# A change to a kernel

A Trainium2 kernel in Tile. Each change is traced through the code before it is run; then its result is given, and at the end why.

## The inputs

From the reference program:

~~~python
D_MODEL = 1024
BATCH = 1
SEQ = 1024
DEPTH = 1
HEAD_DIM = 64
N_Q_HEADS = 8
N_KV_HEADS = 2
Q_REP = N_Q_HEADS // N_KV_HEADS
ATTN_WIDTH = N_Q_HEADS * HEAD_DIM
KV_WIDTH = N_KV_HEADS * HEAD_DIM
WINDOW = 128
ATTN_BLOCK = 128
N_GMLP_GROUPS = 8
GMLP_WIDTH = D_MODEL - ATTN_WIDTH
GMLP_GROUP_DIM = GMLP_WIDTH // N_GMLP_GROUPS
CHUNK = 128
MIX_WIDTH = ATTN_WIDTH + GMLP_WIDTH
IN_WIDTH = ATTN_WIDTH + 2 * KV_WIDTH + 2 * GMLP_WIDTH
N_EXPERTS = 32
TOP_K = 4
D_FF = D_MODEL
SWIGLU_LIMIT = 7.0
SWIGLU_ALPHA = 1.702
MOE_BLOCK = 128
LN_EPS = 1e-5
DEEPNORM_ALPHA = (2.0 * DEPTH) ** 0.25
DEEPNORM_BETA = (8.0 * DEPTH) ** -0.25
NEG_INF = -1e30
kernel_name = "hybrid_swa_sink_gmlp_moe_deepnorm"
~~~

The reference program's inputs, by name, type and shape:

~~~text
x: float32 [1, 1024, 1024]
w_in: float32 [1, 1024, 1792]
b_in: float32 [1, 1792]
sinks: float32 [1, 8]
ln_v_g: float32 [1, 512]
ln_v_b: float32 [1, 512]
w_spatial: float32 [1, 8, 128, 128]
b_spatial: float32 [1, 8, 128]
w_out: float32 [1, 1024, 1024]
b_out: float32 [1, 1024]
ln1_g: float32 [1, 1024]
ln1_b: float32 [1, 1024]
w_router: float32 [1, 1024, 32]
b_router: float32 [1, 32]
w_gate: float32 [1, 32, 1024, 1024]
b_gate: float32 [1, 32, 1024]
w_up: float32 [1, 32, 1024, 1024]
b_up: float32 [1, 32, 1024]
w_down: float32 [1, 32, 1024, 1024]
b_down: float32 [1, 32, 1024]
ln2_g: float32 [1, 1024]
ln2_b: float32 [1, 1024]
~~~

## The kernel

This version passes the check below. Parts that the changes do not touch are left out, as marked.

~~~python
import math
from contextlib import ExitStack
import concourse.bass as bass
import concourse.tile as tile
from concourse import mybir
from concourse._compat import with_exitstack
F32 = mybir.dt.float32
F32R = mybir.dt.float32r
F16 = mybir.dt.float16
I32 = mybir.dt.int32
AF = mybir.ActivationFunctionType
OP = mybir.AluOpType
AX = mybir.AxisListType
PSUM = bass.MemoryType.PSUM
DRAM = bass.MemoryType.DRAM
S, D, NB = 1024, 1024, 8
# ... lines 17 to 21 left out
NE = 32
# ... lines 23 to 25 left out
CAP = [256, 244, 216, 204, 192, 186, 180, 172, 164, 160, 154, 150, 148, 144, 140, 136,
# ... lines 27 to 42 left out
CAP = [CAP[r] for r in ORDER]
NFL = NE * 12
def whole(m):
    return (m + 15) // 16 * 16
class Layer:
    def __init__(self, tc, ctx, a):
        self.tc, self.nc, self.a = tc, tc.nc, a
        self.base = ctx.enter_context(tc.tile_pool(name="base", bufs=1))
        self.dram = ctx.enter_context(tc.tile_pool(name="dram", bufs=1, space=DRAM))
    def consts(self):
# ... lines 53 to 78 left out
        nc.gpsimd.tensor_scalar(self.dummy[:, 1:2], self.dummy[:, 0:1], -1.0, None, op0=OP.mult)
# ... lines 80 to 114 left out
    def mixer(self):
# ... lines 116 to 123 left out
        with ExitStack() as right:
            def pool(n):
                return right.enter_context(tc.tile_pool(name=n, bufs=1, side="right"))
            self.pl = pool("pl")
            with ExitStack() as main:
                self.px, self.pwt = (main.enter_context(tc.tile_pool(name=n, bufs=1, side="right")) for n in ("px", "pwt"))
                raw = ExitStack()
                self.prw = raw.enter_context(tc.tile_pool(name="prw", bufs=1, side="right"))
                self.project(raw)
        self.pb = self.left.enter_context(tc.tile_pool(name="pb", bufs=1))
# ... lines 134 to 137 left out
    def project(self, raw):
        tc, nc, a = self.tc, self.nc, self.a
        px, pl, pwt, prw, ps = self.px, self.pl, self.pwt, self.prw, self.ps
# ... lines 141 to 151 left out
        def split_w(n):
            t = RW.pop(n)
# ... lines 154 to 160 left out
            W.setdefault(units[n][0], []).append((wh, wl))
# ... lines 162 to 170 left out
        def t_mm(i):
            h = seq[i][0]
            (wh, wl), = W.pop(i)
            pt = ps.tile([128, 512], F32, name="psp", bufs=2)
# ... lines 175 to 179 left out
        def t_out(i, pt):
# ... lines 181 to 183 left out
            if pc[0] == "q":
                nc.scalar.activation(self.q[:, c, hs], pt, AF.Identity, bias=self.bT[:, c:c + 1])
            elif pc == "k":
                for z in range(2):
                    zs = slice(64 * z, 64 * z + 64)
                    nc.vector.tensor_scalar(self.kbd[zs, z, hs], pt[zs], self.bT[zs, c:c + 1], None, op0=OP.add)
            elif pc == "v":
                vt = pl.tile([128, 4, 128], F32, name="vt", bufs=1)
                nc.scalar.activation(vt.rearrange("p a b -> p (a b)"), pt, AF.Identity, bias=self.bT[:, c:c + 1])
                def back():
                    pv = ps.tile([128, 4, 128], F32, name="pst", bufs=2)
                    for t in range(4):
                        nc.tensor.transpose(pv[:, t], vt[:, t], self.iden)
                    nc.vector.tensor_copy(self.v[:, 4 * h:4 * h + 4], pv)
                slots.setdefault(i + 1, []).append(back)
            else:
                nc.scalar.activation(self.u[:, c - 6, hs], pt, AF.Gelu_apprx_tanh, bias=self.bT[:, c:c + 1])
        def m_block(i, t, w):
            h, pc = seq[i]
            b, n = 4 * h + t, int(pc[1])
            pm = ps.tile([128, 512], F32, name="psp", bufs=2)
            ts = slice(128 * t, 128 * t + 128)
            for k in range(8):
                wh, wl = w[k // 4]
                nc.tensor.matmul(pm[:, :256], xh[h, k][:, ts], wh[:, k % 4], start=(k == 0), stop=False)
                nc.tensor.matmul(pm[:, :256], xl[h, k][:, ts], wh[:, k % 4], start=False, stop=False)
                nc.tensor.matmul(pm[:, :256], xh[h, k][:, ts], wl[:, k % 4], start=False, stop=(k == 7))
            g = self.g[:, b, 256 * n:256 * n + 256]
            nc.vector.tensor_add(g, pm[:, :256], self.bvg[:, 256 * n:256 * n + 256])
# ... lines 213 to 216 left out
        def ln1(b):
# ... lines 218 to 221 left out
            nc.vector.tensor_reduce(st[:, 0], g, axis=AX.X, op=OP.add)
            nc.vector.tensor_scalar(st[:, 1], st[:, 0], 1.0 / 64, None, op0=OP.mult)
            nc.vector.tensor_sub(g, g, bc(st[:, 1]))
            nc.scalar.activation(sq, g, AF.Square)
        def ln2(b):
            g, st, sq = LN[b]
            nc.vector.tensor_reduce(st[:, 2], sq, axis=AX.X, op=OP.add)
            nc.vector.tensor_scalar(st[:, 2], st[:, 2], 1.0 / 64, EPS, op0=OP.mult, op1=OP.add)
            nc.gpsimd.tensor_tensor(st[:, 3], st[:, 2], self.mhalf, op=OP.pow)
        def ln3(b):
            g, st, sq = LN.pop(b)
# ... lines 233 to 236 left out
        slots = {}
        def later(i, f, *x):
            slots.setdefault(i, []).append(lambda: f(*x))
# ... lines 240 to 272 left out
        for i, (h, pc) in enumerate(seq):
# ... lines 274 to 279 left out
            else:
                w = W.pop(i)
# ... lines 282 to 299 left out
            for f in slots.pop(i, []):
# ... lines 301 to 319 left out
    def stages(self):
        nc, a, p, ps = self.nc, self.a, self.pk, self.ps
# ... lines 322 to 331 left out
        def scores_mm(b, c):
            k0 = max(b - 1, 0) * 128
            nk = 256 if b else 128
            pp = PS[b, c] = ps.tile([128, 2, 256], F32, name="psc", bufs=2)
            nc.tensor.matmul(pp[:, :, :nk], self.q[:, c, 128 * b:128 * b + 128], self.kbd[:, :, k0:k0 + nk],
                             start=True, stop=True)
        def scores_max(b, c):
# ... lines 339 to 344 left out
            s, st, pp = P[b], ST[b], PS.pop((b, c))
            for z in range(2):
                i = 2 * c + z
                nc.vector.tensor_tensor_reduce(out=s[:, c, z, :nk], in0=pp[:, z, :nk], in1=m0, scale=0.125,
                                               scalar=self.sink[:, i:i + 1], op0=OP.add, op1=OP.max,
                                               accum_out=st[:, 0, i:i + 1])
        def exps(b):
            nk = 256 if b else 128
            s, st = P[b], ST[b]
            nc.vector.tensor_scalar(st[:, 1], st[:, 0], -1.0, None, op0=OP.mult)
            nc.vector.tensor_add(st[:, 2], self.sink, st[:, 1])
            for i in range(8):
                nc.scalar.activation(s[:, i // 2, i % 2, :nk], s[:, i // 2, i % 2, :nk], AF.Exp, bias=st[:, 1, i:i + 1],
                                     accum_out=st[:, 3, i:i + 1])
            nc.scalar.activation(st[:, 2], st[:, 2], AF.Exp)
        def weigh(b):
            nk = 256 if b else 128
            s, st = P[b], ST.pop(b)
            nc.vector.tensor_add(st[:, 4], st[:, 3], st[:, 2])
            nc.vector.reciprocal(st[:, 4], st[:, 4])
            for i in range(8):
                nc.vector.tensor_scalar(s[:, i // 2, i % 2, :nk], s[:, i // 2, i % 2, :nk], st[:, 4, i:i + 1], None,
                                        op0=OP.mult)
        def turn(b):
            s = P.pop(b)
            for i, kb in blocks(b):
                for z in range(2):
                    pp = ps.tile([128, 4, 128], F32, name="pst", bufs=2)
# ... lines 373 to 375 left out
                    nc.scalar.copy(t, pp)
# ... lines 377 to 380 left out
        def attend_mm(b):
            mh, ml = mixed(b)
            po = PS[b] = ps.tile([128, 4, 128], F32, name="pso", bufs=2)
            n = len(blocks(b))
            for i, kb in blocks(b):
                for z in range(2):
                    nc.tensor.matmul(po[64 * z:64 * z + 64], self.v[:, kb, 64 * z:64 * z + 64], PT.pop((b, i, z)),
                                     start=(i == 0), stop=(i == n - 1))
            nc.scalar.copy(mh[:, 0:4], po)
        def attend_ml(b):
            mh, ml = MX[b]
            nc.vector.tensor_sub(ml[:, 0:4], PS.pop(b), mh[:, 0:4].bitcast(F32))
        def gate(b):
            mh, ml = mixed(b)
            pg = ps.tile([128, 4, 128], F32, name="pso", bufs=2)
# ... lines 396 to 404 left out
        def gate_cp(b):
            mh, ml = mixed(b)
            sg = PS.pop((b, "g"))
            nc.scalar.copy(mh[:, 4:8], sg)
            nc.vector.tensor_sub(ml[:, 4:8], sg, mh[:, 4:8].bitcast(F32))
        for f in (scores_mm, scores_max, exps, gate_cp, weigh, turn, attend_mm, attend_ml, gate):
            setattr(self, f.__name__, f)
    def start_out(self):
        tc, nc, a = self.tc, self.nc, self.a
        pt = self.pt = self.left.enter_context(tc.tile_pool(name="pt", bufs=1))
# ... lines 415 to 424 left out
    def weights(self):
# ... lines 426 to 428 left out
        def wo_split(m):
            w = self.wo[m]
            n, cs = m // 4, slice(128 * (m % 4), 128 * (m % 4) + 128)
            nc.scalar.activation(woh[n][:, :, cs], w, AF.Copy)
            nc.vector.tensor_sub(wol[n][:, :, cs], w, woh[n][:, :, cs].bitcast(F32))
            if m < 3:
                self.wo.append(self.wo_piece(m + 5))
# ... lines 436 to 442 left out
    def blocks(self):
        nc, a = self.nc, self.a
        pb, pt, ps = self.pb, self.pt, self.ps
# ... lines 446 to 448 left out
        l1g = self.row(pb, "ln1_g", D)
        l1b = self.row(pb, "ln1_b", D)
# ... lines 451 to 453 left out
        H, PO, HT, PL, TK, P3, HI = {}, {}, {}, {}, {}, {}, {}
# ... lines 455 to 458 left out
        def out_mm(b, n, ks=(4, 5, 6, 7, 0, 1, 2, 3)):
            mh, ml = MX[b]
            if 4 in ks:
                PO[b, n] = ps.tile([128, 512], F32, name="psp", bufs=2)
# ... lines 463 to 467 left out
        def out_add(b, n):
            x = XB[b]
            cs = slice(512 * n, 512 * n + 512)
            nc.vector.tensor_add(x[:, cs], PO.pop((b, n)), x[:, cs])
            if n == 0:
                HT[b] = pb.tile([128, 2, 6], F32, name="bn", bufs=2), pb.tile([128, 4], F32, name="mv", bufs=2)
            nc.vector.bn_stats(HT[b][0][:, n], x[:, cs])
            if n:
                self.scale1(*HT[b])
# ... lines 477 to 491 stand in the diff
                if b == NB - 2:
                    nc.vector.tensor_mul(x, x, l1g)
                nc.vector.tensor_add(x, x, l1b)
# ... lines 495 to 502 stand in the diff
        def norm3a(b):
            hi = HI[b] = pt.tile([128, 2, D], F16, name="t4k", bufs=3)
            nc.scalar.activation(hi[:, 0], XB[b], AF.Copy, scale=HS)
        def norm3b(b, keep=True):
            h, hi = XB[b], HI.pop(b)
            nc.vector.scalar_tensor_tensor(hi[:, 1], h, HS, hi[:, 0], op0=OP.mult, op1=OP.subtract,
                                           accum_out=self.FH[:, b:b + 1])
            nc.sync.dma_start(self.htab[128 * b:128 * b + 128], hi.rearrange("p a d -> p (a d)"))
            if keep:
                keep_h(b)
        def keep_h(b):
            h = XB[b]
            rows = slice(128 * b, 128 * b + 128)
            nc.sync.dma_start(self.h32[rows], h)
            ha = pt.tile([128, D], F32, name="t4k", bufs=3)
            if b < NB - 2:
                nc.gpsimd.tensor_scalar(ha, h, ALPHA, None, op0=OP.mult)
            else:
                nc.scalar.mul(ha, h, ALPHA)
            nc.sync.dma_start(self.acc[rows], ha)
        def route1(b, ns=(0, 1)):
# ... lines 524 to 527 left out
            for n in ns:
                pp = ps.tile([128, 4, 128], F32, name="psc", bufs=2)
# ... lines 530 to 532 left out
                nc.scalar.copy(hT[:, 4 * n:4 * n + 4], pp)
        def route2(b):
            hT = H.pop(b)
            pp = PL[b] = ps.tile([128, 512], F32, name="pst", bufs=2)
# ... lines 537 to 547 left out
        def route3a(b):
            p2 = ps.tile([128, 512], F32, name="psc", bufs=2)
            nc.tensor.matmul(p2[:, :32], PL.pop(b), self.i4, start=True, stop=True)
# ... lines 551 to 555 left out
            nc.gpsimd.tensor_scalar(gt[:, 32:33], t8[:, 0:1], -1.0, None, op0=OP.mult)
            TK[b] = gt, t8, lg
        def route3b(b):
            gt, t8, lg = TK[b]
            nc.scalar.activation(gt[:, 0:32], lg, AF.Exp, bias=gt[:, 32:33])
            nc.scalar.activation(gt[:, 36:40], t8[:, 0:4], AF.Exp, bias=gt[:, 32:33], accum_out=gt[:, 33:34])
# ... lines 562 to 571 left out
        def route4a(b):
            mk = self.M[:, b]
            p3 = P3[b] = ps.tile([128, 512], F32, name="pst", bufs=2)
# ... lines 575 to 579 left out
        def route4p(b):
# ... lines 581 to 583 left out
            nc.vector.scalar_tensor_tensor(sk[:, 0:32], P3.pop(b)[:, :32], 1.0, self.M[:, b], op0=OP.add, op1=OP.mult)
        def route4g(b):
# ... lines 586 to 588 left out
            nc.vector.scalar_tensor_tensor(gt[:, 0:32], gt[:, 0:32], gt[:, 34:35], self.M[:, b], op0=OP.mult, op1=OP.mult)
            nc.vector.tensor_copy(sk[:, 32:64], gt[:, 0:32])
            nc.vector.tensor_sub(gt[:, 0:32], gt[:, 0:32], sk[:, 32:64])
            nc.vector.tensor_scalar(sk[:, 64:96], gt[:, 0:32], G2S, None, op0=OP.mult)
        def early_p(b):
            sk = TK[b][1]
            nc.vector.tensor_tensor(self.prod[:, 0], sk[:, None, 0:32].to_broadcast([128, 2, NE]), self.SR, op=OP.mult)
            nc.vector.tensor_reduce(self.PE[:, b], self.prod[:, 0], axis=AX.X, op=OP.max)
        def route5(b):
            p4 = ps.tile([128, 1024], F16, name="pst", bufs=2)
            nc.tensor.transpose(p4[:96, :128], TK.pop(b), self.iden16)
# ... lines 600 to 606 left out
        for b in range(NB - 1):
# ... lines 608 to 612 left out
            do(norm1, b - 1)
# ... lines 614 to 667 left out
        norm1(b - 1)
# ... lines 669 to 676 left out
        self.places(0, b - 2)
        out_mm(b, 1, (0, 1, 2, 3))
        route1(b - 1)
        self.out.close()
        self.open_more()
        self.loads()
# ... lines 683 to 694 stand in the diff
        norm3a(b)
# ... lines 696 to 709 stand in the diff
        self.places(b - 1, b)
        self.hi(0, 1)
        route4p(b)
        early_p(b)
        self.places(b, b + 1)
        self.rows()
        self.lo(0, 0)
# ... lines 717 to 723 stand in the diff
        for i in (b - 2, b - 1, b):
            route5(i)
        self.loads()
    def open_raw(self):
        p = self.praw = self.held.enter_context(self.tc.tile_pool(name="praw", bufs=1, side="right"))
        nc = self.nc
# ... lines 730 to 739 left out
        self.FL = p.tile([128, NFL], F32, name="FL")
# ... lines 741 to 744 left out
        pv = self.ps.tile([128, 512], F32, name="pst", bufs=2)
        for j in range(2):
            nc.tensor.matmul(pv[:, NE * j:NE * j + NE], self.sel[:32, 0, j:j + 1].to_broadcast([32, 128]), self.iden16[:32, :NE],
                             start=True, stop=True)
        nc.vector.tensor_copy(self.SR, pv[:, :2 * NE].rearrange("p (a e) -> p a e", e=NE))
        self.loads()
    def open_more(self):
# ... lines 752 to 754 left out
        self.XT = [p.tile([128, 2 * D], F16, name=f"xg{i}") for i in range(2)]
        self.nxg = 0
    def choose1(self, b):
        nc = self.nc
        pr = self.pr = self.ps.tile([128, 512], F32, name="pso", bufs=2)
        nc.tensor.matmul(pr[:96, :NE], self.ones16[:, :96], self.cum[:, b], start=True, stop=True)
        for g in range(3):
            nc.tensor.matmul(pr[32 * g:32 * g + 32, 64:65], self.cum[:, b], self.ones16[:, 0:1], start=True, stop=True,
                             tile_position=(0, 32 * g))
    def choose2(self):
        nc, p, pr = self.nc, self.pk, self.pr
# ... lines 766 to 768 left out
        nc.vector.tensor_copy(row, pr[:96, :NE])
        nc.vector.tensor_copy(w[:, 0:1], pr[:96, 64:65])
        nc.vector.scalar_tensor_tensor(eq, row, w[:, 0:1], self.tri, op0=OP.is_equal, op1=OP.mult)
        nc.vector.scalar_tensor_tensor(eq, row, w[:, 0:1], eq, op0=OP.is_gt, op1=OP.add, accum_out=w[:, 1:2])
# ... lines 773 to 778 left out
    def chosen(self):
        nc, p, ps = self.nc, self.base, self.ps
        w, sel = self.chw, self.sel
        pe = ps.tile([128, 512], F32, name="pso", bufs=2)
# ... lines 783 to 785 left out
        nc.vector.scalar_tensor_tensor(w[:32, 2:3], sel[:32, 0, 1:2], -1.0, sel[:32, 0, 0:1], op0=OP.mult, op1=OP.add)
        self.bump = p.tile([32, 3, NE], F16, name="bump")
        for g in range(3):
            nc.vector.tensor_scalar(self.bump[:, g], self.iden[:32, :NE], w[:32, 2:3], 2048.0, op0=OP.mult, op1=OP.mult)
    def ahead(self, b0, b1):
        nc, n = self.nc, b1 - b0
        pv = self.ps.tile([128, 4, 128], F32, name="pso", bufs=2)
        for i in range(n):
            nc.tensor.matmul(pv[:, i // 4, 8 * (i % 4):8 * (i % 4) + 6], self.TS[:, b0 + i],
                             self.sel.rearrange("p a e -> p (a e)"), start=True, stop=True)
        for i in range(0, n, 4):
            m = min(4, n - i)
            v = pv[:, i // 4, :8 * m].rearrange("p (b q) -> p b q", q=8)
# ... lines 799 to 808 left out
    def rows(self):
        nc = self.nc
        ways = []
        for j, o in ((0, 0), (0, 128), (1, 0)):
            ways.append((j, o, min(whole(CAP[j]) - o, 128), self.ps.tile([128, 512], F32, name="pso" if j == 0 else "psc", bufs=2)))
# ... lines 814 to 816 left out
                if b == 0:
                    nc.tensor.matmul(pt[:m, 0:2], self.iden16[:, :m], self.dum16, start=True, stop=False)
                nc.tensor.matmul(pt[:m, 0:2], self.OHE[:, b, c:c + m], self.V[:, b, 0], start=False, stop=(b == NB - 1))
        for j, o, m, pt in ways:
            t = self.praw.tile([128, 4], F32, name="ixf", bufs=4)
            ix = self.IDX[j, o] = self.praw.tile([128, 1], I32, name="ix", bufs=16)
            nc.vector.tensor_copy(t[:m, 0:2], pt[:m, 0:2])
# ... lines 824 to 830 stand in the diff
            for b in range(NB):
                self.nc.tensor.matmul(pt[:m, 4 * i:4 * i + 4].rearrange("p (a c) -> p a c", c=2), self.OHE[:, b, c:c + m],
                                      self.cols(b, j), start=(b == 0), stop=(b == NB - 1))
        for i, (j, o, m) in enumerate(ways):
            self.weight(j, o, m, pt[:, 4 * i:4 * i + 4])
    def weight(self, j, o, m, src):
        nc, p = self.nc, self.praw
        t = p.tile([128, 4], F32, name="ixf", bufs=4)
        nc.scalar.copy(t[:m, 2:3], src[:m, 2:3])
        gw = self.GW[j, o] = p.tile([128, 1], F32, name="gw", bufs=16)
        nc.scalar.activation(gw[:m], src[:m, 3:4], AF.Identity, scale=1.0 / G2S, bias=t[:m, 2:3])
    def index(self, j, o, m, src):
# ... lines 843 to 845 left out
        nc.scalar.activation(t[:m, 0:1], src[:m, 0:1], AF.Identity, bias=self.dummy[:m, 0:1])
        nc.scalar.activation(ix[:m], src[:m, 1:2], AF.Identity, scale=self.dummy[:m, 1:2], bias=t[:m, 0:1])
    def gather(self, j, o, m, x=None):
        if x is None:
            x = self.XT[self.nxg % 4]
# ... lines 851 to 854 left out
    def hi(self, i, z):
        if z == 0:
            self.W[i] = self.WT[self.nth[i] % 3]
        self.nc.scalar.activation(self.W[i][:, 0, 4 * z:4 * z + 4], self.RAW[i, z], AF.Copy, scale=WS)
    def lo(self, i, z):
        t = self.W[i][:, :, 4 * z:4 * z + 4]
        self.nc.vector.scalar_tensor_tensor(t[:, 1], self.RAW.pop((i, z)), WS, t[:, 0], op0=OP.mult, op1=OP.subtract,
                                            accum_out=self.FL[:, self.nfl:self.nfl + 1])
        self.nfl += 1
    def plan(self):
        pieces, at = self.pieces, self.at = [], {}
# ... lines 866 to 871 stand in the diff
                if t % 2:
                    seq += prev[t // 2:t // 2 + 1]
        s, e = NE - 2, NE - 1
        seq += [("g", s, 0), ("d", s - 2, 0), ("u", s, 0), ("d", s - 2, 1), ("g", s, 1), ("d", s - 1, 0), ("u", s, 1),
                ("d", s - 1, 1), ("g", e, 0), ("d", s, 0), ("d", s, 1), ("u", e, 0), ("g", e, 1), ("u", e, 1), None,
                ("d", e, 0), ("d", e, 1)]
        for pc in seq:
            if pc:
                at[pc] = len(pieces)
            pieces.append(pc or (None, 0, 0))
# ... lines 882 to 888 left out
    def loads(self, most=NFL):
        nc, a, E, BI = self.nc, self.a, self.E, self.BI
        end = len(self.halves)
        while self.summed and end <= self.nld < min(self.nfl + len(self.RW), end + NB // 2):
            v = self.nld - end
            w = self.RW[RING[(self.nld - 4) % 7]].rearrange("p (t a) c -> p t (a c)", t=2)
            nc.sync.dma_start(w, self.acc[256 * v:256 * v + 256].rearrange("(t p) c -> p t c", t=2))
            self.X += [w[:, t] for t in range(2)]
            self.nld += 1
        while self.nld < min(self.nfl + len(self.RW), end, most):
            i, z = self.halves[self.nld]
            kind, j, hf = self.pieces[i]
            if j not in E:
                src = self.early[0:1, j:j + 1] if j < 2 else self.slot_e[0:1, j:j + 1]
                E[j] = nc.sync.value_load(src, min_val=0, max_val=NE - 1)
                BI[j] = self.praw.tile([128, 24], F32, name="bi", bufs=6)
                nc.sync.dma_start(BI[j], a["b_e"][bass.ds(E[j], 1)].rearrange("o p c -> p (o c)"))
            w = self.RAW[i, z] = self.RW[self.nld if self.nld < 4 else RING[(self.nld - 4) % 7]]
            nc.sync.dma_start(w, a["w_" + kind][bass.ds(E[j], 1), hf, :, 4 * z:4 * z + 4].rearrange("o p k c -> p (o k) c"))
            self.nld += 1
    def rank(self):
        nc, p, ps = self.nc, self.pm, self.psm
        self.PP = p.tile([128, NB, NE], F16, name="PP")
        w = p.tile([96, 8], F32, name="rkw")
        row = p.tile([128, NE], F32, name="crow")
# ... lines 914 to 920 stand in the diff
        nc.tensor.matmul(pr[:96, 64:65], self.bump.rearrange("p a e -> p (a e)"), self.ones16[:32, 0:1], start=False, stop=True)
        nc.tensor.matmul(pr[:32, 65:66], tot[:, 0], self.ones16[:, 0:1], start=True, stop=True)
        nc.vector.tensor_copy(row, pr[:, :NE])
        nc.vector.tensor_copy(w[:, 0:1], pr[:96, 64:65])
        eq = p.tile([96, NE], F32, name="eq")
        nc.vector.scalar_tensor_tensor(eq, row[:96], w[:, 0:1], self.tri, op0=OP.is_equal, op1=OP.mult)
        nc.vector.scalar_tensor_tensor(eq, row[:96], w[:, 0:1], eq, op0=OP.is_gt, op1=OP.add,
                                       accum_out=w[:, 1:2])
        perm = p.tile([96, 96], F16, name="perm")
        nc.vector.tensor_scalar(perm, self.ibd, w[:, 1:2], None, op0=OP.is_equal)
# ... lines 931 to 937 stand in the diff
        nc.vector.tensor_copy(self.slot_e, pe[0:1, 0:32])
        self.slot_c = p.tile([1, NE], F32, name="slot_c")
        nc.vector.tensor_copy(self.slot_c, pe[0:1, 32:64])
# ... lines 941 to 947 stand in the diff
            for i in range(2):
                nc.scalar.copy(self.V[:, 4 * g:4 * g + 4, 1:, i], pv[:, :, 32 + 32 * i:64 + 32 * i])
    def moe(self):
        tc, nc, a, pm, ps, pmm = self.tc, self.nc, self.a, self.pw, self.psm, self.pm
        IDX, GW, XG, W = self.IDX, self.GW, self.XG, self.W
        XT, HID, YT = {}, {}, {}
        self.XT += [pm.tile([128, 2 * D], F16, name=f"xg{i}") for i in range(2, 4)]
# ... lines 955 to 960 left out
        def onehot(j):
            n = wide(j)
            oh = OH[j] = pm.tile([128, NB, n], F16, name="oh", bufs=1)
            nc.vector.tensor_tensor(oh, self.iota1[:, None, :n].to_broadcast([128, NB, n]),
                                    self.PP[:, :, j:j + 1].to_broadcast([128, NB, n]), op=OP.is_equal)
        def rows_of(j):
            oh = OH.pop(j)
            pt = ps.tile([128, 512], F32, name="pt", bufs=2)
            for i, (o, m) in enumerate(subs(j)):
                m = whole(m)
                p4 = PT[j, o] = pt[:, 4 * i:4 * i + 4]
                for b in range(NB):
                    nc.tensor.matmul(p4[:m].rearrange("p (a c) -> p a c", c=2), oh[:, b, o:o + m], self.cols(b, j), start=(b == 0), stop=(b == NB - 1))
        def index(j):
            for o, m in subs(j):
                src, m = PT.pop((j, o)), whole(m)
# ... lines 977 to 981 left out
        XP = {}
        def xpose(j, o, m):
            if o == 0:
                XT[j] = pm.tile([128, 2, 8, CAP[j]], F16, name=f"xt{j % 2}", bufs=1)
            x = XG.pop((j, o))
            for z in range(2):
                pt = XP[j, o, z] = ps.tile([128, 8, 128], F16, name="pt", bufs=2)
                for k in range(8):
                    nc.tensor.transpose(pt[:, k, :m], x[:m, z * D + 128 * k:z * D + 128 * k + 128],
# ... lines 991 to 997 stand in the diff
            n = 3 * ks[0]
            for k in range(*ks):
                for wz, xz in ((0, 0), (0, 1), (1, 0)):
                    nc.tensor.matmul(out, w[:, wz, k, 128 * fc:128 * fc + 128], x[:, xz, k], start=(n == 0), stop=(n == 23))
                    n += 1
        def bc(t, c0, nf, n):
            return t[:, c0:c0 + nf, None].to_broadcast([128, nf, n])
        def groups(j):
            nf = 4 if CAP[j] <= 128 and j < NE - 1 else 2
            return [(f, nf) for f in range(0, 4, nf)]
        def multiply(i):
            kind, j, hf = pieces[i]
            n = CAP[j]
            w = W.pop(i)
            x = (HID if kind == "d" else XT)[j]
            for f, nf in groups(j):
                pt = ps.tile([128, 512], F32, name="p" + kind, bufs=2)
                pt = PG[kind, j, hf, f] = pt[:, :nf * n].rearrange("p (f n) -> p f n", n=n)
                if (kind, j, hf) != ("d", NE - 1, 0):
                    for q in range(nf):
                        mm(pt[:, q], w, x, f + q)
            if (kind, j, hf) == ("d", NE - 1, 0):
                for q in range(2):
                    for ks in ((0, 4), (4, 8)):
                        for f, nf in groups(j):
                            mm(PG[kind, j, hf, f][:, q], w, x, f + q, ks)
        GV, UV = {}, {}
        def evac(k, out, src, bi, c, nf, n):
            if k == "g":
                for q in range(nf):
                    nc.scalar.activation(out[:, q], src[:, q], AF.Identity, scale=1.0 / (HS * WS), bias=bi[:, c + q:c + q + 1])
            else:
                nc.vector.scalar_tensor_tensor(out, src, 1.0 / (HS * WS), bc(bi, c, nf, n), op0=OP.mult, op1=OP.add)
        def tmp(nm, n, nf):
            return pm.tile([128, 512], F32, name=nm, bufs=2)[:, :nf * n].rearrange("p (f n) -> p f n", n=n)
        def gate1(j, hf, f, nf):
            n, c = CAP[j], 4 * hf + f
            gv = GV[j, c] = tmp("gv", n, nf)
            evac("g", gv, PG.pop(("g", j, hf, f)), BI[j], c, nf, n)
            nc.vector.tensor_scalar(gv, gv, LIMIT, None, op0=OP.min)
        def gate2(j, c):
            nc.scalar.activation(GV[j, c], GV[j, c], AF.Gelu_apprx_sigmoid)
        def glu1(j, hf, f, nf):
            n, c = CAP[j], 4 * hf + f
            if c == 0:
                HID[j] = pm.tile([128, 2, 8, n], F16, name=f"hid{j % 2}", bufs=2)
            uv = UV[j, c] = tmp("uv", n, nf)
            evac("u", uv, PG.pop(("u", j, hf, f)), BI[j], 8 + c, nf, n)
            nc.vector.tensor_scalar(uv, uv, LIMIT, -LIMIT, op0=OP.min, op1=OP.max)
        def glu3(j, c):
            nc.vector.scalar_tensor_tensor(UV[j, c], UV[j, c], 1.0, GV[j, c], op0=OP.add, op1=OP.mult)
        def glu4(j, c, nf):
            nc.scalar.activation(HID[j][:, 0, c:c + nf], UV[j, c], AF.Copy, scale=ZS)
        def glu5(j, c, nf):
            h = HID[j][:, :, c:c + nf]
            nc.vector.scalar_tensor_tensor(h[:, 1], UV[j, c], ZS, h[:, 0], op0=OP.mult, op1=OP.subtract)
        def down(j, hf, f, nf):
            n = CAP[j]
            c = 4 * hf + f
            if c == 0:
                YT[j] = pm.tile([128, 8, wide(j)], F32, name="yt", bufs=1)
                if wide(j) > n:
                    nc.gpsimd.memset(YT[j][:, :, n:], 0.0)
            nc.vector.scalar_tensor_tensor(YT[j][:, c:c + nf, :n], PG.pop(("d", j, hf, f)), 1.0 / (ZS * WS),
                                           bc(BI[j], 16 + c, nf, n), op0=OP.mult, op1=OP.add)
        YP = {}
        def turn(j, o, m):
            m = whole(m)
            for g in range(2):
                pt = YP[j, o, g] = ps.tile([128, 4, 128], F32, name="pt", bufs=2)
                for i in range(4):
                    nc.tensor.transpose(pt[:m, i], YT[j][:, 4 * g + i, o:o + m], self.iden)
        def combine(j, o, m):
            m = whole(m)
            y = pm.tile([128, D], F32, name="y", bufs=2)
            for g in range(2):
                nc.scalar.activation(y[:m, 512 * g:512 * g + 512], YP.pop((j, o, g))[:m].rearrange("p a b -> p (a b)"),
                                     AF.Copy, scale=GW[j, o][:m])
            nc.gpsimd.indirect_dma_start(out=self.acc, out_offset=bass.IndirectOffsetOnAxis(ap=IDX[j, o][:m], axis=0),
                                         in_=y[:m], in_offset=None, compute_op=OP.add)
        TL = NE - 1
        def last1(j):
            m = whole(CAP[j])
            y = self.yl = pm.tile([128, D], F32, name="y", bufs=2)
            for g in range(2):
                cs = slice(512 * g, 512 * g + 512)
                nc.scalar.activation(y[:m, cs], YP.pop((j, 0, g))[:m].rearrange("p a b -> p (a b)"),
                                     AF.Copy, scale=GW[j, 0][:m])
                nc.vector.tensor_add(self.xl[:m, cs], self.xl[:m, cs], y[:m, cs])
        def last2(j):
            m = whole(CAP[j])
            self.sums(self.xl[:m], self.fmv[:m, :, NB], self.junk[:m])
            nc.gpsimd.indirect_dma_start(out=self.acc, out_offset=bass.IndirectOffsetOnAxis(ap=IDX[j, 0][:m], axis=0),
                                         in_=self.yl[:m], in_offset=None, compute_op=OP.add)
        def last3(j):
            m = whole(CAP[j])
            x, mv = self.xl, self.fmv[:, :, NB]
            for g in range(2):
                cs = slice(512 * g, 512 * g + 512)
                nc.vector.scalar_tensor_tensor(x[:m, cs], x[:m, cs], mv[:m, 0:1], self.l2g[:m, cs], op0=OP.add, op1=OP.mult)
                nc.vector.scalar_tensor_tensor(x[:m, cs], x[:m, cs], mv[:m, 2:3], self.l2b[:m, cs], op0=OP.mult, op1=OP.add)
            nc.gpsimd.indirect_dma_start(out=a["out"], out_offset=bass.IndirectOffsetOnAxis(ap=IDX[j, 0][:m], axis=0),
                                         in_=x[:m], in_offset=None)
        n = len(pieces)
        ev = {}
        for j in range(NE):
# ... lines 1104 to 1114 stand in the diff
                for f in (turn, combine):
                    ev.setdefault((at["d", j, 1] + 2 + q, f.__name__), []).append((f, (j, o, m)))
        def run(i, *names):
            for nm in names:
                for f, x in ev.pop((i, nm), []):
                    f(*x)
        rank = self.rank()
        next(rank)
        for i in range(-4, n + 4):
            run(i, "index", "turn", "xpose")
# ... lines 1125 to 1133 stand in the diff
            gr = groups(j)
            sp = [(i + LA, z) for z in range(2)] if 1 < i + LA < n and pieces[i + LA][0] else []
            def each(k, fn, *x):
                if kind == k:
                    for f, nf in gr:
                        fn(*[{"j": j, "hf": hf, "f": f, "nf": nf, "c": 4 * hf + f}[q] for q in x])
            for st in SEQ["last" if (kind, j, hf) == ("u", NE - 1, 1) else kind]:
# ... lines 1141 to 1143 left out
                elif st == "l0" or st == "l1":
                    for x in sp[int(st[1]):int(st[1]) + 1]:
                        lo(*x)
                elif st == "g1":
                    each("g", gate1, "j", "hf", "f", "nf")
                elif st == "g2":
                    each("g", gate2, "j", "c")
                elif st == "u1":
                    each("u", glu1, "j", "hf", "f", "nf")
                elif st == "u3":
                    each("u", glu3, "j", "c")
                elif st == "u4":
                    each("u", glu4, "j", "c", "nf")
                elif st == "u5":
                    each("u", glu5, "j", "c", "nf")
                elif st == "d1":
                    each("d", down, "j", "hf", "f", "nf")
                else:
# ... lines 1162 to 1169 stand in the diff
                self.fmv = pmm.tile([128, 4, NB + 1], F32, name="fmv")
                self.xl, self.junk = (x.bitcast(F32) for x in self.XT[2:])
            if i == n - 5:
                self.summed = True
                m = whole(CAP[TL])
                nc.gpsimd.indirect_dma_start(out=self.xl[:m], out_offset=None, in_=self.acc,
                                             in_offset=bass.IndirectOffsetOnAxis(ap=IDX[TL, 0][:m], axis=0))
            self.loads()
# ... lines 1178 to 1183 left out
        assert not ev
    def sums(self, x, mv, junk):
        nc, m = self.nc, x.shape[0]
        nc.scalar.activation(junk, x, AF.Copy, accum_out=mv[:, 3:4])
        nc.scalar.mul(mv[:, 0:1], mv[:, 3:4], -1.0 / D)
        nc.scalar.activation(junk, x, AF.Square, bias=mv[:, 0:1], accum_out=mv[:, 1:2])
        nc.gpsimd.tensor_scalar(mv[:, 1:2], mv[:, 1:2], 1.0 / D, EPS, op0=OP.mult, op1=OP.add)
        nc.gpsimd.tensor_tensor(mv[:, 2:3], mv[:, 1:2], self.mhalf[:m, 0:1], op=OP.pow)
    def first_norm(self, f, b):
        nc, a = self.nc, self.a
        x, mv = self.X[b], self.fmv[:, :, b]
        if f == "s":
            self.sums(x, mv, self.junk)
        else:
            nc.vector.scalar_tensor_tensor(x, x, mv[:, 0:1], self.l2g, op0=OP.add, op1=OP.mult)
            nc.vector.scalar_tensor_tensor(x, x, mv[:, 2:3], self.l2b, op0=OP.mult, op1=OP.add)
            nc.sync.dma_start(a["out"][128 * b:128 * b + 128], x)
    def flags(self, pm):
        nc = self.nc
        bad = pm.tile([128, NFL + NB], F32, name="bad")
        nc.vector.tensor_scalar(bad[:, :NFL], self.FL, 0.0, 0.0, op0=OP.mult, op1=OP.not_equal)
        nc.vector.tensor_scalar(bad[:, NFL:], self.FH, 0.0, 0.0, op0=OP.mult, op1=OP.not_equal)
        bs = pm.tile([128, 1], F16, name="bads")
        nc.vector.tensor_reduce(bs, bad, axis=AX.X, op=OP.max)
        pt = self.psm.tile([128, 512], F32, name="pt", bufs=2)
        nc.tensor.matmul(pt[:, 0:1], self.ones16, bs, start=True, stop=True)
        self.ok = pm.tile([128, 1], F32, name="okf")
        nc.vector.tensor_scalar(self.ok, pt[:, 0:1], 0.5, None, op0=OP.is_lt)
        self.flag = pm.tile([1, 4], I32, name="flag")
        most = pm.tile([1, 1], F32, name="most")
        nc.vector.tensor_scalar(self.over[:, NE:], self.ok[0:1], -1.0, 1.0, op0=OP.mult, op1=OP.add)
# ... lines 1215 to 1217 left out
    def rescue(self):
        tc, nc, a, pm = self.tc, self.nc, self.a, self.pm
        flag, ok = self.flag, self.ok
        some = nc.values_load(flag[0:1, 0:1], min_val=0, max_val=S)
        with tc.If(some > 0):
            with tc.tile_pool(name="rq", bufs=1) as p, tc.tile_pool(name="psq2", bufs=1, space=PSUM) as ps:
# ... lines 1224 to 1227 left out
                nc.vector.tensor_scalar(first, first, ok, None, op0=OP.mult)
# ... lines 1229 to 1243 left out
                with tc.If(allr > 0):
                    for b in range(NB):
                        x = p.tile([128, D], F32, name="x", bufs=2)
                        nc.sync.dma_start(x, self.h32[128 * b:128 * b + 128])
                        nc.vector.tensor_scalar(x, x, ALPHA, None, op0=OP.mult)
                        nc.sync.dma_start(self.acc[128 * b:128 * b + 128], x)
                nk = nc.values_load(which[0:1, 0:1], min_val=0, max_val=NE * NB)
                with tc.For_i(0, nk, 1):
                    nc.vector.tensor_scalar(step, nb, cur[:, 0:1], None, op0=OP.is_le)
                    nc.vector.tensor_reduce(cur[:, 1:2], step, axis=AX.X, op=OP.add)
                    nc.vector.tensor_copy(which[:, 1:2], cur[:, 1:2])
                    nc.vector.tensor_scalar(cur[:, 0:1], cur[:, 0:1], 1.0, None, op0=OP.add)
                    j = nc.values_load(which[0:1, 1:2], min_val=0, max_val=NE - 1)
                    self.block(p, ps, j, first[:, bass.ds(j, 1)])
                self.norm_rows(*(p.tile([128, D], F32, name=n) for n in ("l2g", "l2b")))
                with tc.tile_pool(name="pf", bufs=1) as self.pf:
                    self.final()
    def block(self, p, ps, j, past):
# ... lines 1262 to 1267 left out
        at = p.tile([128, 1], F32, name="at")
# ... lines 1269 to 1273 left out
        nc.vector.tensor_scalar(io, self.iota1[:, :128], at, None, op0=OP.add)
        nc.vector.tensor_scalar(past, at, 128.0, None, op0=OP.add)
        oh = p.tile([128, NB, 128], F16, name="oh")
        for b in range(NB):
            nc.vector.tensor_scalar(oh[:, b], io, pj[:, b:b + 1], None, op0=OP.is_equal)
        pt = ps.tile([128, 512], F32, name="pa", bufs=1)
        for b in range(NB):
            nc.tensor.matmul(pt[:, :4], oh[:, b], vj[:, b], start=(b == 0), stop=(b == NB - 1))
# ... lines 1282 to 1284 left out
        nc.vector.scalar_tensor_tensor(t[:, 0:1], t[:, 1:2], self.dummy[:, 1:2], t[:, 0:1], op0=OP.mult, op1=OP.add)
        nc.vector.tensor_scalar(ix, t[:, 0:1], self.dummy[:, 0:1], None, op0=OP.add)
        gw = p.tile([128, 1], F32, name="gw")
        nc.vector.scalar_tensor_tensor(gw, t[:, 3:4], 1.0 / G2S, t[:, 2:3], op0=OP.mult, op1=OP.add)
# ... lines 1289 to 1291 left out
        def turn(src, name):
            dst = p.tile([128, NB, 128], F32, name=name)
            for g in range(2):
                pp = ps.tile([128, 4, 128], F32, name="pb", bufs=2)
# ... lines 1296 to 1299 left out
        def product(kind, hf, rhs, name):
            w = p.tile([128, 8, 512], F32, name="w", bufs=2)
            nc.sync.dma_start(w, a["w_" + kind][bass.ds(e, 1), hf].rearrange("o p k c -> p (o k) c"))
            pp = ps.tile([128, 4, 128], F32, name=name, bufs=1)
# ... lines 1304 to 1311 left out
        for hf in range(2):
            pg = product("g", hf, xT, "pg")
            pu = product("u", hf, xT, "pu")
            gv = p.tile([128, 4, 128], F32, name="gv")
            uv = p.tile([128, 4, 128], F32, name="uv")
            nc.vector.tensor_add(gv, pg, bc(4 * hf))
            nc.vector.tensor_scalar(gv, gv, LIMIT, None, op0=OP.min)
            nc.scalar.activation(gv, gv, AF.Gelu_apprx_sigmoid)
            nc.vector.tensor_add(uv, pu, bc(8 + 4 * hf))
            nc.vector.tensor_scalar(uv, uv, LIMIT, -LIMIT, op0=OP.min, op1=OP.max)
            nc.vector.scalar_tensor_tensor(hid[:, 4 * hf:4 * hf + 4], uv, 1.0, gv, op0=OP.add, op1=OP.mult)
        yt = p.tile([128, 8, 128], F32, name="yt")
        for hf in range(2):
            py = product("d", hf, hid, "pg")
            nc.vector.tensor_add(yt[:, 4 * hf:4 * hf + 4], py, bc(16 + 4 * hf))
        y = turn(lambda i: yt[:, i], "yr")
        nc.vector.tensor_scalar(y, y, gw, None, op0=OP.mult)
        nc.gpsimd.indirect_dma_start(out=self.acc, out_offset=bass.IndirectOffsetOnAxis(ap=ix, axis=0),
                                     in_=y.rearrange("p a b -> p (a b)"), in_offset=None, compute_op=OP.add)
# ... lines 1331 to 1335 left out
    def final(self):
# ... lines 1337 to 1339 left out
        mv = p.tile([128, 4, NB], F32, name="mv")
        def col(k, b):
            return mv[:, k, b:b + 1]
        def stats(b):
            for n in range(2):
                nc.vector.bn_stats(st[:, b, n], x[b][:, 512 * n:512 * n + 512])
            nc.vector.bn_aggr(mv[:, 0:2, b], st[:, b])
            nc.vector.tensor_scalar(col(1, b), col(1, b), EPS, None, op0=OP.add)
            nc.gpsimd.tensor_tensor(col(2, b), col(1, b), self.mhalf[:, 0:1], op=OP.pow)
        def scale(b):
            if b in self.BY_DVE:
                nc.vector.scalar_tensor_tensor(x[b], x[b], col(0, b), self.l2g, op0=OP.subtract, op1=OP.mult)
                nc.vector.scalar_tensor_tensor(x[b], x[b], col(2, b), self.l2b, op0=OP.mult, op1=OP.add)
            else:
                nc.vector.tensor_scalar(col(3, b), col(0, b), col(2, b), -1.0, op0=OP.mult, op1=OP.mult)
                nc.scalar.activation(x[b], x[b], AF.Identity, scale=col(2, b), bias=col(3, b))
# ... lines 1356 to 1358 left out
        def add(b):
# ... lines 1360 to 1364 left out
        for i in range(NB + 3):
            for f, d in ((stats, 0), (scale, 1), (mul, 2), (add, 3)):
                if 0 <= i - d < NB:
                    f(i - d)
    def scale1(self, st, mv):
        nc = self.nc
        nc.vector.bn_aggr(mv[:, 0:2], st)
        nc.vector.tensor_scalar(mv[:, 1:2], mv[:, 1:2], EPS, None, op0=OP.add)
        nc.gpsimd.tensor_tensor(mv[:, 2:3], mv[:, 1:2], self.mhalf[:, 0:1], op=OP.pow)
    def scale2(self, mv):
        self.nc.vector.tensor_scalar(mv[:, 3:4], mv[:, 0:1], mv[:, 2:3], -1.0, op0=OP.mult, op1=OP.mult)
    def run(self):
        tc = self.tc
        with tc.manual_schedule():
# ... lines 1379 to 1381 left out
            self.keep = self.held.enter_context(tc.tile_pool(name="keep", bufs=1, side="right"))
            with ExitStack() as self.left:
                self.pk = self.left.enter_context(tc.tile_pool(name="pk", bufs=1))
                self.ps = self.left.enter_context(tc.tile_pool(name="psx", bufs=1, space=PSUM))
                self.mixer()
            with tc.tile_pool(name="pm", bufs=1) as self.pm:
                with tc.tile_pool(name="pw", bufs=1) as self.pw, tc.tile_pool(name="psm", bufs=1, space=PSUM) as self.psm:
# ... lines 1389 to 1394 left out
def lay(x, w_in, b_in, sinks, ln_v_g, ln_v_b, w_spatial, b_spatial, w_out, b_out, ln1_g, ln1_b, w_router, b_router, w_gate, b_gate,
# ... lines 1396 to 1420 left out
    bias = np.stack([b_gate[0], b_up[0], b_down[0]], 1).reshape(NE, 24, 128)
    d["b_e"] = c(bias.transpose(0, 2, 1))
    slots = np.full((3, 32, 3, NE), -1.0, np.float32)
# ... lines 1424 to 1441 left out
~~~

## The check

Each version is built for the chip and then run in the instruction-level simulator with its race detector on. The run must end, and the outputs must be finite and agree with the reference within bounds. A version can fail by a data race, a semaphore race, a deadlock, NaN or inf, wrong values, a read of memory that it has not written, or a refusal by the build. The simulator fills memory that was never written with NaN and refuses most reads of bytes that still belong to an earlier tile. Tile gives a tile its slot at its first write; tiles of one tag take their slots in the order in which the code first writes them, while other ready work may be reordered; a deadlock over slots is found when the kernel is built. The race detector takes semaphore waits and drains, with what follows from them, as order. Queue order serves between TensorE's matmuls and transposes, except in the row-tile case below; on another engine it does not order a compute instruction's write after an earlier compute instruction's read, whatever the distance. It also counts as data races, when nothing orders them, two engines on one PSUM bank and 32-partition quadrant, reads included; two matmuls from different row tiles of one tiling mode into one bank and quadrant; and two Pool instructions in which different Q7 cores both read or both write the same 16 partitions, the cores being counted from each operand's start partition. A wait on an engine's compute instruction covers its earlier compute instructions. Most reads of SBUF or PSUM bytes last written under another tensor's name are refused, padding included.

## Change 1, to the kernel above

~~~diff
--- before.py
+++ after.py
@@ -477,15 +477,16 @@
         def norm1(b):
             x = XB[b]
             st, mv = HT.pop(b)
-            self.scale2(mv)
             if b < NB - 1:
+                self.scale2(mv)
                 nc.scalar.activation(x, x, AF.Identity, scale=mv[:, 2:3], bias=mv[:, 3:4])
                 if b < NB - 2:
                     nc.gpsimd.tensor_mul(x, x, l1g)
                 return
             for n in range(2):
                 cs = slice(512 * n, 512 * n + 512)
-                nc.scalar.activation(x[:, cs], x[:, cs], AF.Identity, scale=mv[:, 2:3], bias=mv[:, 3:4])
+                nc.vector.scalar_tensor_tensor(x[:, cs], x[:, cs], mv[:, 0:1], l1g[:, cs], op0=OP.subtract, op1=OP.mult)
+            HT[b] = mv
         def norm2(b):
             x = XB[b]
             if b < NB - 1:
@@ -495,8 +496,7 @@
                 return
             for n in range(2):
                 cs = slice(512 * n, 512 * n + 512)
-                nc.vector.tensor_mul(x[:, cs], x[:, cs], l1g[:, cs])
-                nc.vector.tensor_add(x[:, cs], x[:, cs], l1b[:, cs])
+                nc.vector.scalar_tensor_tensor(x[:, cs], x[:, cs], HT[b][:, 2:3], l1b[:, cs], op0=OP.mult, op1=OP.add)
         def norm3(b):
             norm3a(b)
             norm3b(b)
@@ -683,12 +683,12 @@
         out_add(b, 1)
         norm3a(b - 1)
         route2(b - 1)
+        norm1(b)
         route2b(b - 1)
-        norm1(b)
-        norm3b(b - 1, False)
         route4a(b - 2)
         route3a(b - 1)
         norm2(b)
+        norm3b(b - 1, False)
         route1(b, (0,))
         route4p(b - 2)
         early_p(b - 2)
@@ -696,14 +696,15 @@
         route1(b, (1,))
         route3b(b - 1)
         keep_h(b - 1)
+        norm3b(b, False)
         self.hi(0, 0)
         self.places(b - 2, b - 1)
         route4a(b - 1)
         route2(b)
         route2b(b)
-        norm3b(b, False)
         route3a(b)
         route3b(b)
+        keep_h(b)
         route4p(b - 1)
         early_p(b - 1)
         route4a(b)
@@ -717,7 +718,6 @@
         self.hi(1, 0)
         self.lo(0, 1)
         self.loads()
-        keep_h(b)
         self.hi(1, 1)
         for i in (b - 2, b - 1, b):
             route4g(i)
@@ -824,7 +824,7 @@
             nc.vector.scalar_tensor_tensor(ix[:m], t[:m, 1:2], self.dummy[:m, 1:2], t[:m, 0:1], op0=OP.mult, op1=OP.add)
             self.gather(j, o, m, self.WT[2][:, 0, :4].rearrange("p k c -> p (k c)") if o else None)
     def weights_of(self):
-        pt = self.psm.tile([128, 512], F32, name="pt", bufs=2)
+        pt = self.psm.tile([128, 512], F32, name="pd", bufs=2)
         ways = [(j, o, min(whole(CAP[j]) - o, 128)) for j, o in ((0, 0), (0, 128), (1, 0))]
         for i, (j, o, m) in enumerate(ways):
             c = j * whole(CAP[0]) + o
@@ -866,6 +866,8 @@
         seq = []
         for s in range(0, NE - 2, 2):
             own = [(k, j, hf) for hf in range(2) for j in (s, s + 1) for k in "gu"]
+            if s == 0:
+                own = [(k, j, hf) for hf in range(2) for k in "gu" for j in (s, s + 1)]
             prev = [("d", j, hf) for j in (s - 2, s - 1) for hf in range(2)] if s else []
             for t, pc in enumerate(own):
                 seq.append(pc)
@@ -914,7 +916,7 @@
         tot = p.tile([128, 3, NE], F16, name="tot")
         nc.vector.tensor_copy(tot, self.cum[:, NB:NB + 1].to_broadcast([128, 3, NE]))
         yield
-        pr = ps.tile([128, 512], F32, name="pt", bufs=2)
+        pr = ps.tile([128, 512], F32, name="pd", bufs=2)
         nc.tensor.matmul(pr[:, :NE], self.ones16, tot[:, 0], start=True, stop=False)
         nc.tensor.matmul(pr[:, :NE], self.ones16[:32], self.bump[:, 0], start=False, stop=True)
         nc.tensor.matmul(pr[:96, 64:65], tot.rearrange("p a e -> p (a e)"), self.ones16[:, 0:1], start=True, stop=False)
@@ -931,7 +933,7 @@
         cnt = p.tile([32, 1], F16, name="cnt")
         nc.vector.tensor_copy(cnt, pr[:32, 65:66])
         yield
-        pe = ps.tile([128, 512], F32, name="pt", bufs=2)
+        pe = ps.tile([128, 512], F32, name="pd", bufs=2)
         nc.tensor.matmul(pe[0:1, 0:32], self.ecol, perm[0:32, 0:32], start=True, stop=True)
         nc.tensor.matmul(pe[0:1, 32:64], cnt, perm[0:32, 0:32], start=True, stop=True)
         self.slot_e = p.tile([1, NE], I32, name="slot_e")
@@ -941,7 +943,7 @@
         self.over = p.tile([1, NE + 1], F32, name="over")
         nc.gpsimd.tensor_sub(self.over[:, 0:NE], self.slot_c, self.first)
         for g in range(2):
-            pv = ps.tile([128, 4, 128], F32, name="pt", bufs=2)
+            pv = ps.tile([128, 4, 128], F32, name="pd", bufs=2)
             for i in range(4):
                 nc.tensor.matmul(pv[:, i, :96], self.TS[:, 4 * g + i], perm, start=True, stop=True)
             nc.vector.tensor_copy(self.PP[:, 4 * g:4 * g + 4], pv[:, :, 0:32])
@@ -991,7 +993,7 @@
                                         self.iden16[:m, :m])
         def xcopy(j, o, m):
             for z in range(2):
-                nc.scalar.copy(XT[j][:, z, :, o:o + m], XP.pop((j, o, z))[:, :, :m])
+                (nc.vector.tensor_copy if j == 0 and z else nc.scalar.copy)(XT[j][:, z, :, o:o + m], XP.pop((j, o, z))[:, :, :m])
         pieces, at, BI, hi, lo = self.pieces, self.at, self.BI, self.hi, self.lo
         OH, PT, PG = {}, {}, {}
         def mm(out, w, x, fc, ks=(0, 8)):
@@ -1104,11 +1106,11 @@
             t = at["g", j, 0]
             t0 = 3 * j - 5
             for k, (f, d) in enumerate(((onehot, 11), (rows_of, 10), (index, 9), (gather, 8)) if j > 1 else ()):
-                i = j - 1 + k // 2 if j < 4 else max(t - d, t0 + k)
+                i = j - 2 + k // 2 if j < 4 else max(t - d, t0 + k)
                 ev.setdefault((i, f.__name__), []).append((f, (j,)))
             for q, (o, m) in enumerate(subs(j)):
                 for f in (xpose, xcopy):
-                    ev.setdefault((max(t - 3 + q, q - 2 if j == 0 else 1), f.__name__), []).append((f, (j, o, m)))
+                    ev.setdefault((max(t - 3 + q, q - 2 if j == 0 else 0), f.__name__), []).append((f, (j, o, m)))
                 if j == TL:
                     ev.setdefault((at["d", j, 1] + 2, "turn"), []).append((turn, (j, o, m)))
                     continue
@@ -1125,9 +1127,10 @@
             if i == -4:
                 next(rank)
             if i == -1:
-                for z in range(2):
-                    lo(1, z)
-                    self.loads()
+                lo(1, 0)
+                next(rank, None)
+                lo(1, 1)
+                self.loads()
             if i == 4:
                 self.weights_of()
             kind, j, hf = pieces[i - 1] if 0 < i <= n else (None, 0, 0)
@@ -1162,8 +1165,6 @@
                     run(i, st)
             if 0 <= i < n and pieces[i][0]:
                 multiply(i)
-            if i == 0:
-                next(rank, None)
             run(i, "rows_of")
             if i == n - 7:
                 self.norm_rows(*(x.bitcast(F32) for x in self.XT[:2]))
~~~

### Trace

1. Hunks in order.
 - norm1, last block: the scalar normalisation becomes a DVE `scalar_tensor_tensor` with `mv[:, 0:1]` and `l1g`; `scale2` is skipped; `HT[b] = mv`.
 - norm2, last block: two DVE ops become one, with `HT[b][:, 2:3]` and `l1b`.
 - Tail order: `norm1(b)`, `norm3b(b - 1, False)`, `norm3b(b, False)` and `keep_h(b)` move (tag `t4k`, bufs 3; DRAM `htab`, `h32`, `acc`).
 - PSUM: `weights_of` and `rank` go from tag `pt` to tag `pd` (2 banks each).
 - `plan`: the first eight pieces become g0 g1 u0 u1 per half, which moves `at`, weight loads, and tags `pg`, `pu`, `gv`, `uv`.
 - `xcopy`: j = 0, z = 1 goes to DVE.
 - Events for j = 2, 3 move one trip earlier; `xpose` of j = 1 moves to trip 0.
 - The third `next(rank)` moves from trip 0 to trip -1.

2. norm1/norm2. The new arithmetic is ((x - mean) * g) * rstd + beta, the same value as before. `mv[:, 0:2]` comes from `bn_aggr` and `mv[:, 2:3]` from the Pool `pow` in `scale1`, which `out_add(b, 1)` calls before `norm1(b)`. Column 3 is no longer written for b = 7 and is no longer read. `HT.pop(b)` yields the pair and `HT[b] = mv` puts back the tile, so `HT[b][:, 2:3]` is a [128, 1] scalar. Are the operands legal? Both tensor inputs are SBUF tiles from partition 0, so the quadrant rule of the Trainium skill's VectorE page is met. `mv` has two slots and no later block takes one. Closed by `nc.gpsimd.tensor_tensor(mv[:, 2:3], ...)`.

3. Tail order and `t4k`. Among the first writes in the printed tail, new order: hi6 in `norm3a(b - 1)`, hi7 in `norm3a(b)`, ha6 in `keep_h(b - 1)`, ha7 in `keep_h(b)`. The old order is the same four. The last reader of hi6 is the `htab` DMA of `norm3b(b - 1, False)`. That is now after `norm2(b)` but still ahead of both `keep_h` calls. No inversion arises. `norm3b(b, False)` still follows `norm3a(b)`, which fills `HI[7]`. Closed.

4. PSUM tags. `psm` holds `pt`, `pg`, `pu`, `pd`, two banks each, which makes 8; no tag is added. `pd` users in order: pr (trip -4), pe, pv, pv (trip -1), `weights_of` (trip 4), then the first down piece. With s = 0 there is no `prev`, so pieces 0 to 7 are g/u; for s = 2 the first d follows t = 1, at index 10. pr is read into `row`, `w`, `cnt` before the second yield; pe is copied out before pv needs more; both pv are copied to `PP` and `V`. Closed by those copies.

5. Third `next(rank)` at trip -1. The generator yields after `tot` and after `cnt`; the calls are before the loop, at -4 and at -1, so pe, `slot_e`, `PP` and `V` are written by trip -1. `onehot(2)` at trip 0 (i = j - 2 + 0) reads `PP`, and `rows_of(2)` at trip 0 reads `V` through `cols`. Both come after. Whether the stage list for kind None holds "onehot" is left out, so its presence at trip 0 is undecided. `loads` reads `slot_e` only for j of 2 or more, and pieces 0 to 7 remain j = 0 and 1.

6. `xpose` of j = 1. `at["g", 1, 0]` is now 1, so the event sits at max(-2, 0) = 0. `run(i, "index", "turn", "xpose")` opens trip 0, and `xcopy` runs in the kind None list, as it must for j = 0 at trips -2 and -1. `multiply(1)` at trip 1 then finds `XT[1]`. `pt` takes: two at -2, two at -1, two at 0, each pair copied in its own trip; then `rows_of(2)` at 0, with `index(2)` at 1. Two slots serve. The DVE copy from F16 PSUM to F16 SBUF is a legal read. Closed.

7. `pg` and `pu` under the new piece order. `rows` treats expert slot 0 as two row blocks (o = 0, 128) and slot 1 as one, so CAP[0] exceeds 128 and CAP[1] does not. `groups(0)` gives nf = 2, hence f = 0 and 2; `groups(1)` gives nf = 4, hence f = 0. Piece 0 (g0) takes both `pg` banks; at trip 1 `gate1(0, ...)` empties them before `multiply(1)` writes the next. Piece 2 (u0) takes both `pu`, and `glu1` at trip 3 empties them before `multiply(3)`. Closed.

8. `gv`, by hand. `tmp` gives `pm.tile([128, 512], F32, name=nm, bufs=2)`.
 - Trip 1, kind g, j = 0: `gate1` at f = 0 takes gv slot 0 as `GV[0, 0]`; at f = 2 it takes slot 1 as `GV[0, 2]`.
 - Trip 2, kind g, j = 1: `gate1` at f = 0 asks for a third gv tile, `GV[1, 0]`.
 Does anything release a slot by then? The last reader of `GV[0, 0]` is `glu3(0, 0)`: `nc.vector.scalar_tensor_tensor(UV[j, c], UV[j, c], 1.0, GV[j, c], ...)`. It belongs to kind u of j = 0, now piece 2, so its stage is trip 3. In the old order g0 u0 g1 u1 that stage came at trip 2, before the `gate1` of j = 1 at trip 3, and two slots sufficed.

9. Does the wait close a cycle?
 - The ScalarE evacuation in `evac("g", ...)` of trip 2 writes `GV[1, 0]` and waits for `glu3(0, 0)` on DVE.
 - The DVE op `nc.vector.tensor_scalar(gv, gv, LIMIT, None, op0=OP.min)` of trip 2 waits for that evacuation.
 - `glu1(0)` and `glu3(0, 0)` stand behind it on the DVE queue, at trip 3. The Trainium skill's TensorE page calls ScalarE and VectorE queues strict FIFO.
 - So ScalarE waits for a DVE instruction placed behind one that waits for ScalarE.
 Could reordering break it? In data flow alone `glu3(0, 0)` does not need `GV[1, 0]`: it needs u0, its weights and a uv slot. A scheduler free to lift `glu1` and `glu3` above the `gate1` of j = 1 would escape. The kernel runs inside `with tc.manual_schedule():`, and its stage lists are hand-ordered per engine, which points to the written order being kept. Then the slot request has no release ahead of it.

10. `uv` for comparison. u0 takes both slots at trip 3; `glu4` and `glu5` of the same trip are their last readers, before u1's `glu1` at trip 4. No inversion. `HID` is tagged by j % 2, so j = 0 and j = 1 do not meet. The second half repeats the gv pattern: g0 at pieces 4, 5 against u0 at piece 6.

11. Weighing. Numerics, `t4k`, `pd` and rank timing close. The None stage list for `onehot` is unseen and carries no verdict. The one found fault is three gv tiles live on two slots, with the release written behind an instruction on the same queue that waits for the request; it is met at trip 2, while the program is built. The forecast is a slot deadlock, with the doubt resting on how much the scheduler may reorder.

Verdict before the run: it deadlocks (chance of passing: 14 in 100).

### Result

The version deadlocked.

~~~text
DeadlockException: Deadlock detected!
Tile gv_3898 (needed by I-3899, InstActivation from kernel.py::1030) is waiting for a slot of tag 'gv' (without tag= or offset=, a tile's tag is its name) of pool 'pw' (bufs=2); all of that tag's slots are held by gv_3744, gv_3748.
Tile pu_4043 (needed by I-4044, InstMatmult from kernel.py::1003) is waiting for a slot of tag 'pu' (without tag= or offset=, a tile's tag is its name) of pool 'psm' (bufs=2); all of that tag's slots are held by pu_3915, pu_3964.
If the tiles on a line above must be live at the same time, raise bufs= for their tag or give some of them another tag.
  line 1439, in kernel: with tile.TileContext(nc) as tc:
~~~

## Trying a fix

Step 8 found it: gv_3744 and gv_3748 are `GV[0, 0]` and `GV[0, 2]`, and gv_3898 is `GV[1, 0]`. The pu_4043 line follows, `glu1(0, ...)` being stuck behind. Slot 1 needs separate storage in both halves; idle `y` slots supply it within existing SBUF.

~~~diff
--- before.py
+++ after.py
@@ -1035,5 +1035,5 @@
         def gate1(j, hf, f, nf):
             n, c = CAP[j], 4 * hf + f
-            gv = GV[j, c] = tmp("gv", n, nf)
+            gv = GV[j, c] = tmp("y" if j == 1 else "gv", n, nf)
             evac("g", gv, PG.pop(("g", j, hf, f)), BI[j], c, nf, n)
             nc.vector.tensor_scalar(gv, gv, LIMIT, None, op0=OP.min)
~~~

Slot 0 keeps both `gv` slots, slot 1 takes from the two `y` slots, and `glu3` at trips 4 and 8 frees them before any `combine`. The second half follows the same count. Tag `y` already holds [128, D] tiles, so a 512-column tile adds no space. With `gate1` unblocked, `glu1` should empty `pu`. The main doubt is a race or wrong value elsewhere in the change that the deadlock hid. Chance of passing: 77 in 100.

The patched version deadlocked.

~~~text
DeadlockException: Deadlock detected!
Tile xt0_4290 (needed by I-4317, InstTensorCopy from kernel.py::996) is waiting for a slot of tag 'xt0' (without tag= or offset=, a tile's tag is its name) of pool 'pw' (bufs=1); all of that tag's slots are held by xt0_3514.
Tile pt_4435 (needed by I-4436, InstMatmult from kernel.py::992) is waiting for a slot of tag 'pt' (without tag= or offset=, a tile's tag is its name) of pool 'psm' (bufs=2); all of that tag's slots are held by pt_4291, pt_4300.
If the tiles on a line above must be live at the same time, raise bufs= for their tag or give some of them another tag.
  line 1439, in kernel: with tile.TileContext(nc) as tc:
~~~

### A second try, on top of the first

The first try's fault is gone: no line names `gv`. Another that it hid now shows. xt0_4290 is `XT[2]`; xt0_3514 is `XT[0]`, alone in tag `xt0`. `at["g", 2, 0]` is 8, so `xpose` and `xcopy` of j = 2 stand at trip 5 for o = 0 and, likely, at trip 6 for o = 128. The new order in `plan` moves `XT[0]`'s last reader, piece ("u", 0, 1), from 5 to 6. The transposes of o = 128 (pt_4435) stand ahead of `multiply(6)` on TensorE and wait for pt_4291 or pt_4300; `xcopy` at trip 5 frees those only after `multiply(6)`. A repair must put the second block's transposes behind `multiply(6)`: adding one to `t` for j = 2 moves both events one trip later. Slot 3 needs none: trip 8 follows `multiply(7)`.

~~~diff
--- before.py
+++ after.py
@@ -1104,5 +1104,5 @@
         ev = {}
         for j in range(NE):
-            t = at["g", j, 0]
+            t = at["g", j, 0] + (j == 2)
             t0 = 3 * j - 5
             for k, (f, d) in enumerate(((onehot, 11), (rows_of, 10), (index, 9), (gather, 8)) if j > 1 else ()):
~~~

At trip 6 `xcopy` waits for `multiply(6)`, which has only the first block's transposes ahead of it, as trip 5 had in the old order. The second block goes to trip 7 and is copied before `multiply(8)`. The other events of j = 2 use no `t`. No other `pt` user falls on trips 6 and 7, and no space is added. The risk left is a race or a value fault behind both deadlocks. Chance of passing: 80 in 100.

The patched version passed the check.

The run confirms that both deadlocks are gone with the two patches together; the patched version was not run on a chip. The patch cures the fault: `xcopy` for slot 2 now waits for a `multiply(6)` that can issue. It gives up one trip of lead for those transposes and keeps the new piece order. "A repair must put the second block's transposes behind" is too strong: the old order of the second half would also break that cycle. That slot 2 has an o = 128 block was inferred, since the `ORDER` that gives its `CAP` entry is left out; the message fits it, because the transposes of slot 3 do not stand before trip 8, behind `multiply(6)`, and could not close this cycle.

## Why change 1 failed

The deciding rule, from the message and the code, is that where the written order is kept, as under `manual_schedule` here, a slot request with no free slot cannot be met when the instruction that would release a slot stands on its queue behind one that waits, directly or through others, for that request. Before the change u0 ran between g0 and g1, so two `gv` slots sufficed.

The runs showed a second fault with the same rule spread over two tags. A copy into the one-slot tag `xt0` may wait for the last matmul that reads the old tile, as long as nothing ahead of that matmul on TensorE waits for the copy. In the old order the last reader of `XT[0]`, piece ("u", 0, 1), stood at index 5, ahead of the second block's transposes of trip 6. The new order moved it to index 6, behind them, and those transposes need `pt` slots that only the waiting copy frees.

On a chip. The build stops while the instructions are being ordered, so no program exists and nothing reaches a chip.

The trace in hindsight. The forecast of a deadlock was right, and step 8 decided it for `gv`. Step 10 is false at "g0 at pieces 4, 5 against u0 at piece 6": the second half holds g0 at 4, g1 at 5, u0 at 6, u1 at 7. The conclusion drawn there, that the pattern repeats, stands. Step 9 leaned on `manual_schedule` for the kept order, a guess that the result bears out. Step 7 took one group for expert slot 1 from `rows`, whose `min(..., 128)` does not prove it. Steps 5 and 6 rested on the left-out stage lists. Step 6 followed `pt` only through the early trips and never asked when `XT[2]` could take the slot of `XT[0]`; so step 11's "one found fault" left a second deadlock behind the first. The patched version passed once both were mended.

To carry over. When pieces are reordered so that a second producer runs before the first one's consumer, count the live tiles of each tag in the written order and compare with `bufs`, following each held tile to the instruction that last reads it. Where that last reader moved later, check also what stands ahead of it on its queue and whether any of that waits for the new tile's writer.
